# A change to a kernel

A Trainium2 kernel in raw Bass. Each change is traced through the code before it is run; then its result is given, and at the end why.

## The inputs

From the reference program:

~~~python
D_MODEL = 2048
BATCH = 1
SEQ = 256
DEPTH = 1
S5_WIDTH = D_MODEL // 2
S5_GROUP = 16
S5_GROUPS = S5_WIDTH // S5_GROUP
S5_STATE = 64
S5_DT_MIN = 0.001
S5_DT_MAX = 0.1
DN_HEADS = 8
DN_DK = 128
DN_DV = 128
DN_QK_WIDTH = DN_HEADS * DN_DK
DN_V_WIDTH = DN_HEADS * DN_DV
DN_CONV = 4
DN_CHUNK = 64
DN_DT_MIN = 0.001
DN_DT_MAX = 0.1
FFN_DIM = 5632
FFN_CONV = 3
NORM_EPS = 1e-6
OFF_U = S5_WIDTH
OFF_QKV = OFF_U + 2 * DN_QK_WIDTH + DN_V_WIDTH
OFF_Z = OFF_QKV + DN_V_WIDTH
OFF_BETA = OFF_Z + DN_HEADS
OFF_ALPHA = OFF_BETA + DN_HEADS
OFF_GS = OFF_ALPHA + D_MODEL
N_IN = OFF_GS + D_MODEL
SPLITS = [OFF_U, OFF_QKV, OFF_Z, OFF_BETA, OFF_ALPHA, OFF_GS]
GRID_W = 64
CTX_LEN = 256
D_MIX = D_MODEL
D_ATTN = D_MIX // 2
D_RWKV = D_MIX - D_ATTN
HEAD_DIM = 64
N_HEADS_A = D_ATTN // HEAD_DIM
N_KV_HEADS = 4
GQA_GROUP = N_HEADS_A // N_KV_HEADS
WINDOW = 128
BLOCK = 128
BAND = BLOCK + 2 * WINDOW
ROPE_BASE = 10000.0
RWKV_HEAD = 64
N_HEADS_R = D_RWKV // RWKV_HEAD
def setup_inputs(seed=0):
    out = dict(first_inputs(seed))
    for name, value in second_inputs(seed + 1).items():
        if name != "x":
            out[name + "_2"] = value
    return out
def setup_inputs(seed=0):
    import zlib
    import numpy as np
    out = dict(_drawn_inputs(seed))
    spreads = {}
    factors = {'mix_norm_w': 4.271,
     's5_log_dt': 38.352,
     's5_a_re': 64.0,
     's5_a_im': 38.128,
     's5_b_re': 52.584,
     's5_b_im': 54.912,
     's5_c_re': 53.32,
     's5_c_im': 53.736,
     'dn_norm_w': 8.0,
     'ffn_norm_w': 3.855,
     'final_norm_w': 2.742,
     'ada_b_2': 2.781,
     'norm1_g_2': 5.249,
     'norm2_g_2': 26.113,
     'attn_sink_2': 8.0,
     'w_up_2': 13.557,
     'k_k_2': 200.0,
     'k_a_2': 5.173,
     'lnx_g_2': 172.43,
     'lnx_b_2': 200.0,
     'w0_2': 3.664}
    for name, (base, spread) in spreads.items():
        noise = np.random.default_rng([zlib.crc32(name.encode()), seed]).standard_normal(out[name].shape)
        drawn = base * np.exp(spread * noise) if base else spread * noise
        out[name] = jnp.asarray(drawn.astype(out[name].dtype))
    for name, factor in factors.items():
        out[name] = (out[name] * factor).astype(out[name].dtype)
    return out
~~~

## The kernel

This version passes the check below. Parts that the changes do not touch are left out, as marked.

~~~python
import concourse.bass as bass
from concourse import mybir
from contextlib import ExitStack, contextmanager
import numpy as np
F32 = mybir.dt.float32
F32R = mybir.dt.float32r
U32 = mybir.dt.uint32
ALU = mybir.AluOpType
ACT = mybir.ActivationFunctionType
AX = mybir.AxisListType
ds = bass.ds
P = 128
# ... lines 13 to 20 left out
C = 64
NCH = T // C
# ... lines 23 to 33 left out
    def did(self, name):
        assert self.names[self.k % len(self.names)] == name, (self.names[self.k % len(self.names)], name)
        self.k += 1
        return self.sem
    def at(self, i, name):
        return self.sem, i * len(self.names) + (self.names.index(name) + 1)
    def before(self, i, bodies=1):
# ... lines 41 to 55 left out
PARAMS = [("mix_norm", 16), ("ffn_norm", 16), ("final_norm", 16), ("a_re", 32), ("a_im", 32),
          ("log_dt", 32), ("s5_d", 8), ("conv", 96), ("dn_norm", 1), ("a_log", 1), ("dt_bias", 1),
          ("ffn_conv", 264), ("ada_b", 96), ("norm1", 16), ("norm2", 16), ("final2", 16),
          ("sink", 16), ("ts_prev", 28), ("ts_next", 28), ("w0", 16), ("a0", 16), ("k_k", 8),
          ("k_a", 8), ("r_k", 8), ("lnx_g", 8), ("lnx_b", 8)]
COL, _c0 = {}, 0
for _n, _c in PARAMS:
    COL[_n] = _c0
    _c0 += _c
NPAR = _c0
def program(nc, d):
    ctx = ExitStack()
    with ctx:
        base = (nc.sbuf_base + 63) // 64 * 64
        def sb(name, shape, offset, dt=F32):
# ... lines 71 to 79 left out
        par = sb("par", [NPAR], 80)
# ... lines 81 to 95 left out
        def pcol(name, n=0, width=1):
            return par[:, COL[name] + n:COL[name] + n + width]
# ... lines 98 to 138 left out
        d_el = sb("d_el", [2, NCH], H0 + 31.25)
# ... lines 140 to 166 left out
        na = steps("na", "sq0 sq1 sq2 sq3 sqrt")
        nv = steps("nv", "var rec h0 h1 h2 h")
        np_ = steps("np_", "sum")
        sa = steps("split_act", "hi0 hi1 hi2 hi3")
# ... lines 171 to 230 left out
        def norm_act(act, n, x=x):
            for q in range(4):
                act.activation(hf[:, 4 * q:4 * q + 4, :], x[:, 4 * q:4 * q + 4, :], ACT.Square)\
                   .then_inc(na.did(f"sq{q}"), 1)
            act.wait_ge(*nv.at(n, "var"))
            act.activation(rstd[:], var[:], ACT.Sqrt).then_inc(na.did("sqrt"), 1)
        def norm_pe(pe, n):
            for q in range(4):
                pe.wait_ge(*na.at(n, f"sq{q}"))
# ... lines 240 to 242 left out
        def norm_dve(dve, n, w, out, x=x):
# ... lines 244 to 246 left out
            dve.wait_ge(*na.at(n, "sqrt"))
            dve.reciprocal(rstd[:], rstd[:]).then_inc(nv.did("rec"), 1)
            dve.wait_ge(*nv.at(n, "rec"))
# ... lines 250 to 253 left out
        def split_act(act, m, out_hi, n, shift=None):
            for q in range(4):
                act.wait_ge(*nv.at(n, ("h0", "h1", "h2", "h")[q]))
                if shift is None:
                    act.activation(out_hi[:, 4 * q:4 * q + 4, :], hf[:, 4 * q:4 * q + 4, :], ACT.Copy)\
                       .then_inc(sa.did(f"hi{q}"), 1)
                else:
                    for t in range(4 * q, 4 * q + 4):
                        last = act.activation(out_hi[:, t, :], hf[:, t, :], ACT.Identity, bias=shift(t))
                    last.then_inc(sa.did(f"hi{q}"), 1)
        def split_dve(dve, m, out_lo, out_hi, shift=None):
            for q in range(4):
                s = slice(4 * q, 4 * q + 4)
                dve.wait_ge(*sa.at(m, f"hi{q}"))
# ... lines 268 to 279 left out
        def settle(eng):
            eng.sem_inc(settled, 1)
# ... lines 282 to 288 left out
        q_names = " ".join
# ... lines 290 to 298 left out
        l2a = steps("l2_a", "sq sqrt")
        l2v = steps("l2_v", "eps rec mul")
# ... lines 301 to 304 left out
        dna = steps("dn_a", q_names(["k v q e1 bv"] + [f"vn{c}" for c in range(NCH)] + ["sq sqrt"]))
        dnv = steps("dn_v", q_names(
            ["sel df kb el qg kg kd em at aqm aq init"] + [f"ur{c} st{c}" for c in range(NCH)]
            + ["var rec o1 o2"]))
        dnp = steps("dn_p", q_names(
            ["gc eg be kt kk kq vt"] + [f"ks{c} vn{c} o{c} st{c}" for c in range(NCH)] + ["sum"]))
# ... lines 311 to 353 left out
        def ada_columns(pe, block):
            pe.wait_ge(ada_copied, block + 1)
            settle(pe)
# ... lines 357 to 376 left out
        def s5_coef_dve(dve, link):
# ... lines 378 to 385 left out
            for part in (6.28125, 0.0019350051879882812, 3.0199159819567e-07):
                link(dve.scalar_tensor_tensor(w(3), w(4), -part, w(3), ALU.mult, ALU.add))
# ... lines 388 to 398 left out
            link(dve.reciprocal(w(10), w(10)))
# ... lines 400 to 408 left out
        def s5_pool(pool):
            with pool.Fori(0, 8) as i:
                pool.wait_ge(*s5p.before(i))
                settle(pool)
                pool.dma_start(s_bt[:], d["s5_b"][ds(i, 1)].rearrange("a p r n -> p (a r) n")).then_inc(s5_in, 16)
                pool.wait_ge(*s5v.before(i))
                settle(pool)
                pool.dma_start(s_ct[:], d["s5_c"][ds(i, 1)].rearrange("a p q r n -> p (a q) r n")).then_inc(s5_ct_in, 16)
        def s5_act(act):
            with act.Fori(0, 8) as i:
                act.wait_ge(*s5v.before(i))
                act.wait_ge(*s5p.before(i))
                settle(act)
# ... lines 422 to 440 left out
                settle(act)
                act.activation(u[:, ds(i, 1), :], s_y[:], ACT.Gelu).then_inc(s5a.did("gelu"), 1)
                ada_act(act, i * 2 + 1, 1)
        def s5_dve(dve):
# ... lines 445 to 454 left out
            with dve.Fori(0, 8) as i:
# ... lines 456 to 497 left out
                dve.scalar_tensor_tensor(s_y[:], s_u[:], par[:, ds(i + COL["s5_d"], 1)], pa[2][:, 0:T],
# ... lines 499 to 524 left out
        def unit_act(act, n, base_t):
            with act.Fori(0, 4) as i:
                act.wait_ge(*l2v.before(i + 4 * n))
                settle(act)
                act.activation(d_sq[:], qkv[:, ds(i * 2 + base_t, 2), :], ACT.Square).then_inc(l2a.did("sq"), 1)
                act.wait_ge(*l2v.at(i + 4 * n, "eps"))
                act.activation(d_rn[:], d_rn[:], ACT.Sqrt).then_inc(l2a.did("sqrt"), 1)
                if n == 0:
                    ada_act(act, i + 16, 0)
        def unit_pe(pe, n):
            with pe.Fori(0, 4) as i:
                pe.wait_ge(*l2a.at(i + 4 * n, "sq"))
# ... lines 537 to 542 left out
        def unit_dve(dve, n, base_t, scale):
            with dve.Fori(0, 4) as i:
                j = i + 4 * n
                dve.wait_ge(*l2p.at(j, "sum"))
                dve.tensor_scalar(d_rn[:], pa[0][:].rearrange("p (a t) -> p a t", a=2), EPS, scale,
                                  ALU.add, ALU.mult).then_inc(l2v.did("eps"), 1)
                dve.wait_ge(*l2a.at(j, "sqrt"))
                dve.reciprocal(d_rn[:], d_rn[:]).then_inc(l2v.did("rec"), 1)
                dve.wait_ge(*l2v.at(j, "rec"))
# ... lines 552 to 568 left out
        def rows_dve(dve, link):
# ... lines 570 to 577 left out
            for c in range(NCH):
# ... lines 579 to 583 left out
            dve.tensor_tensor(g0.rearrange("p (c t) -> p c t", t=C), gcc[:, :, C - 1:C].broadcast_to([HEADS, NCH, C]),
# ... lines 585 to 649 left out
        def dn_act(act):
            with act.Fori(0, 4) as i:
                act.wait_ge(*dnv.before(i))
                settle(act)
# ... lines 654 to 659 left out
                settle(act)
# ... lines 661 to 666 left out
                for c in range(NCH):
# ... lines 668 to 671 left out
                act.wait_ge(*dnp.at(i, f"st{NCH - 1}"))
                act.activation(d_qg[:], pa[2][:].rearrange("p (a t) -> p a t", a=2), ACT.Square)\
                   .then_inc(dna.did("sq"), 1)
                act.wait_ge(*dnv.at(i, "var"))
                act.activation(d_kg[:], d_kg[:], ACT.Sqrt).then_inc(dna.did("sqrt"), 1)
                ada_act(act, i + ADA_DN, 1)
        def dn_dve(dve):
            def b2(n):
                return pa[n][:].rearrange("p (a t) -> p a t", a=2)
            with dve.Fori(0, 4) as i:
# ... lines 682 to 710 left out
                dve.wait_ge(*dnp.at(i, "kk"))
                dve.tensor_tensor(i_a[:], b4(0), i_a[:], ALU.mult).then_inc(dnv.did("at"), 1)
                dve.tensor_tensor(d_at[:], d_e1[:], bc4(masks[:, 7:8, :]), ALU.mult).then_inc(dnv.did("aqm"), 1)
                dve.wait_ge(*dnv.at(i, "aqm"))
                dve.wait_ge(*dnp.at(i, "kq"))
                dve.tensor_tensor(d_at[:], b4(2), d_at[:], ALU.mult).then_inc(dnv.did("aq"), 1)
                dve.memset(d_s[:], 0.0).then_inc(dnv.did("init"), 1)
                dve.wait_ge(*dnv.at(i, "init"))
                settle(dve)
                invert_dve(dve, i, inv, masks)
                for c in range(NCH):
# ... lines 722 to 725 left out
                    dve.tensor_tensor(d_ur[r], bv, pa[0][r, 0:2 * P].rearrange("p (a n) -> p a n", a=2),
                                      ALU.subtract).then_inc(dnv.did(f"ur{c}"), 1)
# ... lines 728 to 734 left out
                dve.wait_ge(*dna.at(i, "sqrt"))
                dve.reciprocal(d_kg[:], d_kg[:]).then_inc(dnv.did("rec"), 1)
                dve.wait_ge(*dnv.at(i, "rec"))
# ... lines 738 to 742 left out
        def dn_pe(pe):
# ... lines 744 to 748 left out
            with pe.Fori(0, 4) as i:
# ... lines 750 to 757 left out
                each(lambda a, t, m, s: pe.matmul(pa[0][:, m], d_k[:, a, s], d_kb[:, a, s], start=True, stop=True), "kk")
                pe.wait_ge(*dna.at(i, "q"))
                each(lambda a, t, m, s: pe.matmul(pa[2][:, m], d_k[:, a, s], d_q[:, a, s], start=True, stop=True), "kq")
                pe.wait_ge(*dnv.at(i, "kd"))
                each(lambda a, t, m, s: pe.transpose(pa[3][:, m], d_v[:, a, s], ident[:]), "vt")
                pe.wait_ge(*dnv.at(i, "init"))
                settle(pe)
# ... lines 765 to 768 left out
                for c in range(NCH):
# ... lines 770 to 776 left out
                    pe.wait_ge(*dnv.at(i, f"ur{c}"))
                    settle(pe)
# ... lines 779 to 791 left out
                pe.wait_ge(*dna.at(i, "sq"))
# ... lines 793 to 798 left out
        zkv = sb("zkv", [16, T2], A0 + 32)
        zk, zv = zkv[:, 0:8, :], zkv[:, 8:16, :]
        zl = sb("zl", [2, T2], A0 + 64)
        kv = sb("kv", [4, T2], A0 + 68)
        zg = sb("zg", [2, T], A0 + 76)
        zr = sb("zr", [8, T], A0)
        q = sb("q", [8, T], A0 + 8)
        ts0 = sb("ts0", [28], A0 + 78)
        t_cos = sb("t_cos", [T], H0)
        t_sin = sb("t_sin", [T], H0 + 1)
        t_perm = sb("t_perm", [P], H0 + 2)
        t_rot = sb("t_rot", [T], H0 + 2.5)
        t_q = sb("t_q", [T], H0 + 3.5)
        t_s = sb("t_s", [4, T2], H0 + 4.5)
        t_v = sb("t_v", [4, T], H0 + 12.5)
        t_band = sb("t_band", [2, T2], H0 + 16.5)
        t_pt = sb("t_pt", [4, 4, P], H0 + 20.5)
        t_dg = sb("t_dg", [4, P], H0 + 28.5)
        t_st = sb("t_st", [4, 4], H0 + 30.5)
        def pair(name, shape, offset, size):
            return [sb(f"{name}{e}", shape, offset + e * size) for e in range(2)]
        k_s, k_a = pair("k_s", [T2], H0, 2), pair("k_a", [T2], H0 + 4, 2)
        k_kd = sb("k_kd", [T2], H0 + 8)
        k_cs = sb("k_cs", [T2], H0 + 10)
        k_gi = sb("k_gi", [T2], H0 + 12)
        k_gp = sb("k_gp", [T2], H0 + 14)
        j_a, j_t = pair("j_a", [4, P], H0, 2), pair("j_t", [4, P], H0 + 4, 2)
        j_tt, j_p = pair("j_tt", [4, P], H0 + 8, 2), pair("j_p", [4, P], H0 + 12, 2)
        k_kk = sb("k_kk", [T2], H0 + 16)
        k_vt = sb("k_vt", [4, P], H0 + 18)
        k_g, k_bh, k_kh = (pair(n, [T2], H0 + o, 2) for n, o in (("k_g", 20), ("k_bh", 24), ("k_kh", 28)))
        R2, R3, R4, RAW = A0 + 16, A0 + 68, A0 + 78.25, 32
        k_ah = pair("k_ah", [T2], R2, 2)
        k_rh = pair("k_rh", [T], R2 + 4, 1)
        k_nv = pair("k_nv", [2, P], R2 + 6, 1)
        k_ur, k_u, k_S, k_st = (pair(n, [P], R2 + o, 0.5)
                                for n, o in (("k_ur", 8), ("k_u", 9), ("k_S", 10), ("k_st", 11)))
        k_y = sb("k_y", [T], R2 + 12)
        k_x = sb("k_x", [T], R2 + 13)
        k_bo = sb("k_bo", [T], R2 + 14)
        k_ln = sb("k_ln", [T], R2 + 15)
        k_masks = sb("k_masks", [10, P], R3)
        k_bd = sb("k_bd", [P], R3 + 5)
        k_w = sb("k_w", [4, P], R3 + 5.5)
        k_rst = sb("k_rst", [T2], R4)
        k_nt = pair("k_nt", [4, P], R4 + 2.75, 2)
        k_nrm = sb("k_nrm", [T2], R4 + 6.75)
        k_bt, k_kt, k_ab, k_ak = (pair(n, [4, P], RAW + o, 2)
                                  for n, o in (("k_bt", 0), ("k_kt", 4), ("k_ab", 8), ("k_ak", 12)))
        o_hi = sb("o_hi", [KD, T], H0, F32R)
        o_lo = sb("o_lo", [KD, T], H0 + 16, F32R)
        def order(e):
            return range(NCH) if e == 0 else range(NCH - 1, -1, -1)
        xc_in = sem("xc_in")
        mix_set = sem("mix_set")
        att_in, rwk_in = sem("att_in"), sem("rwk_in")
        k_up_in, k_gate_in = sem("k_up_in"), sem("k_gate_in")
        rop = steps("rope_pe", "rot")
        rov = steps("rope_dve", "sin cos add")
        vtp, vta = sem("att_v_pe"), sem("att_v_act")
        ata = steps("att_act", "q p0 p1 p2 p3 e t0 t1 t2 t3 o")
# ... lines 860 to 879 stand in the diff
                               + " ".join(f"im{e}{x} nt{e}{x}" + (f" ab{e}{x} ak{e}{x}" if x == "l" else "")
                                          for e in range(2)) + f" nv0{x} nv1{x} " + ("sum " if x == "c" else "")
                               + turns_of(x, [["ks{e}{x}{c}"], ["u{e}{x}{c}"],
                                              (["y{e}{x}{c}"] if x == "l" else []) + ["st{e}{x}{c}"]])
                               for x in "cl")
                    + " mean gate bonus var")
        k0a, k0v, k0p = steps("k0_act", "sqrt"), steps("k0_dve", "kq sq eps rec kk"), steps("k0_pe", "sum")
        bank = (pa, po)
        jinv = [(sem(f"jinv_pe{e}"), sem(f"jinv_dve{e}"), (j_a[e][:], j_t[e][:], j_tt[e][:], j_p[e][:]), bank[e],
                 "tt" if e == 0 else "t") for e in range(2)]
        def mix_scales(dve, link, row, scale, g):
            link(dve.scalar_tensor_tensor(nscale[:, row, :], scale, 1.0, pcol(g, 0, KD), ALU.add, ALU.mult))
        def project2(pe):
            def piece(rnd, k, o, half, wide, turn):
                tiles = [(s, half * 8 + s) for s in range(8)]
                if not wide:
                    return products(pe, rnd, k, tiles, o % 4, h_hi, h_lo, half == 0, half == 1, turn)
                if turn is not None:
                    pe.wait_ge(free[o % 4], turn)
                pe.wait_ge(lo_ready, rnd * 8 + k + 1)
                for n, (s, t) in enumerate(tiles):
                    hi, lo = (w[:, k % 4, s * P:s * P + P] for w in (w_hi, w_lo))
                    for w, ctx_in, lat_in, last in ((lo, hc_hi, h_hi, False), (hi, hc_lo, h_lo, False),
                                                    (hi, hc_hi, h_hi, True)):
                        first = half == 0 and n == 0 and w is lo
                        end = half == 1 and n == 7 and last
                        pe.matmul(po[o % 4][:, 0:T], w, ctx_in[:, t, :], start=first, stop=False,
                                  skip_group_check=True)
                        mm = pe.matmul(po[o % 4][:, T:T2], w, lat_in[:, t, :], start=False, stop=end,
                                       skip_group_check=True)
                return mm
            def part(rounds, r_off, wide):
                with pe.Fori(0, rounds) as i:
                    for k in range(8):
                        turn = i + (TURN0["w_in2"] + r_off) if k % 2 == 0 else None
                        piece(i + (ROUND0["w_in2"] + r_off), k, k // 2, k % 2, wide(k // 2), turn).then_inc(used, 1)
            part(5, 0, lambda o: True)
            part(1, 5, lambda o: o < 2)
            part(4, 6, lambda o: False)
        def shifted(dve, out, src, n, wide, at, inc):
            if wide:
                out, src = (v.rearrange("p (s t) -> p s t", s=2) for v in (out, src))
                a, b = (slice(None), slice(1, T)), (slice(None), slice(0, T - 1))
            else:
                a, b = (slice(1, T),), (slice(0, T - 1),)
            P0 = (slice(None),)
            dve.tensor_scalar(out, src, ts0[:, n], None, ALU.mult).then_inc(shift_sum, 1)
            dve.wait_ge(shift_sum, at + 1)
            dve.scalar_tensor_tensor(out[P0 + a], src[P0 + b], par[:, ds_of(COL["ts_prev"], n)], out[P0 + a],
                                     ALU.mult, ALU.add).then_inc(shift_sum, 1)
            dve.wait_ge(shift_sum, at + 2)
            dve.scalar_tensor_tensor(out[P0 + b], src[P0 + a], par[:, ds_of(COL["ts_next"], n)], out[P0 + b],
                                     ALU.mult, ALU.add).then_inc(inc, 1)
        shift_sum = sem("shift_sum")
        def ds_of(col, n):
            return ds(n.start + col, 1) if not isinstance(n, slice) else slice(col + n.start, col + n.start + 1)
        def rope_pe(pe, n0, tile, count):
            for j in range(count):
                pe.wait_ge(*rov.before(n0 + j))
                pe.matmul(pa[0][:, 0:T], t_perm[:], tile(j), start=True, stop=True).then_inc(rop.did("rot"), 1)
# ... lines 940 to 960 left out
        def att_pe(pe, g):
            with pe.Fori(0, 4) as i:
# ... lines 963 to 965 left out
                settle(pe)
# ... lines 967 to 984 left out
        def att_act(act, g):
            with act.Fori(0, 4) as i:
                b = i + 4 * g
                act.wait_ge(*ata.before(b))
                settle(act)
# ... lines 990 to 1000 left out
                settle(act)
                act.activation(q[:, ds(b, 1), :], po[0][:, 0:T], ACT.Copy).then_inc(ata.did("o"), 1)
        def att_dve(dve, g):
            with dve.Fori(0, 4) as i:
                b = i + 4 * g
                sink = par[:, ds(b * 2 + COL["sink"], 2)].unsqueeze(2).broadcast_to([P, 2, 2])
# ... lines 1007 to 1022 left out
                dve.reciprocal(st[2], st[2]).then_inc(atv.did("r"), 1)
# ... lines 1024 to 1027 left out
        def ffn_up_act(act, phase, f, round_act):
            def body(i, rnd, k):
# ... lines 1030 to 1037 left out
                if k % 4 == 3:
                    act.wait_ge(ff_prod, j + (KF * f + 1))
                    settle(act)
                    act.activation(f_hi[:, ds(j, 1), :], conv_v[:], ACT.Copy).then_inc(ff_hi, 1)
            round_act(act, phase, 22, body)
        def ffn_up_dve(dve, phase, f, round_dve, conv):
            def body(i, rnd, k):
                o, j = k // 2, i * 2 + k // 4
                w = lambda n: par[:, ds(i * 4 + (COL["ffn_conv"] + 88 * n + o), 1)]
# ... lines 1047 to 1079 left out
                    rnd = i * 3 + (ROUND0[phase] + q // 8)
                    if q % 6 == 5:
                        o = q // 6
                        xt = x[:, ds(i * 4 + o, 1), :]
                        dve.wait_ge(used, rnd * 8 + q % 8 + 1)
                        if f:
                            dve.scalar_tensor_tensor(xt, po[o][:, 0:T], mod[:, ds(i * 4 + (80 + o), 1)], xt,
                                                     ALU.mult, ALU.add).then_inc(free[o], 1)
                        else:
                            dve.tensor_tensor(xt, po[o][:, 0:T], xt, ALU.add).then_inc(free[o], 1)
                    if not final or q + LOOK < 24:
                        split_lo(dve, rnd, q % 8 + LOOK, down_width(q + LOOK))
            with dve.Fori(0, 3 if final else 4) as i:
                body(i, False)
            if final:
                body(3, True)
        def half(a):
            return slice(64 * a, 64 * a + 64)
        def off(x):
            return 0 if x == "c" else T
        def rk_pool(pool):
            def load(j, n, landed):
                pool.dma_start(k_w[:, n:n + 2], d["rk_w"][ds(j, 1), :, n:n + 2, :].rearrange("a p n c -> p (a n) c"))\
                    .then_inc(landed, 16)
            load(0, 0, k_up_in)
            load(0, 2, k_gate_in)
            with pool.Fori(1, 8) as j:
                pool.wait_ge(*rkp.at(j - 1, "a1"))
                settle(pool)
                load(j, 0, k_up_in)
                pool.wait_ge(*rkp.before(j))
                settle(pool)
                load(j, 2, k_gate_in)
        def rk_act(act):
            with act.Fori(0, 8) as j:
                def then(ins, name):
                    ins.then_inc(rka.did(name), 1)
                    act.wait_ge(*rka.at(j, name))
                for e in range(2):
                    act.wait_ge(*rkp.at(j, f"s{e}"))
                    settle(act)
                    then(act.activation(k_s[e][:], bank[e][0][:], ACT.Sigmoid, bias=par[:, ds(j + (COL["w0"] + 8 * e), 1)]),
                         f"s{e}")
                    act.wait_ge(*rkp.at(j, f"a{e}"))
                    settle(act)
                    then(act.activation(k_a[e][:], bank[e][1][:], ACT.Sigmoid, bias=par[:, ds(j + (COL["a0"] + 8 * e), 1)]),
                         f"a{e}")
                act.wait_ge(*rkp.at(j, "vt"))
                then(act.activation(k_vt[:], b4(3), ACT.Copy), "vt")
                for e in range(2):
                    act.wait_ge(*rkv.at(j, f"sm{e}"))
                    then(act.activation(k_g[e][:], k_cs[:], ACT.Exp, scale=-DECAY), f"g{e}")
                    then(act.activation(k_gi[:], k_cs[:], ACT.Exp, scale=DECAY), f"gi{e}")
                    then(act.activation(k_gp[:], k_gp[:], ACT.Exp, scale=-DECAY), f"gp{e}")
                    act.wait_ge(*rkp.at(j, f"bt{e}"))
                    then(act.activation(k_bt[e][:], quarters(bank[e][2]), ACT.Copy), f"bt{e}")
                    act.wait_ge(*rkp.at(j, f"kt{e}"))
                    then(act.activation(k_kt[e][:], quarters(bank[e][3]), ACT.Copy), f"kt{e}")
                for x in "cl":
                    for e in range(2):
# ... lines 1140 to 1154 stand in the diff
                then(act.activation(k_ln[:], k_y[:], ACT.Square), "sq2")
                act.wait_ge(*rkv.at(j, "eps2"))
                then(act.activation(k_ln[:], k_ln[:], ACT.Sqrt), "sqrt2")
        def first_keys_dve(dve):
            dve.tensor_scalar(k_kk[:], zk[:, 0, :], pcol("k_k"), None, ALU.mult).then_inc(k0v.did("kq"), 1)
            dve.wait_ge(*k0v.at(0, "kq"))
            dve.tensor_tensor(k_nrm[:], k_kk[:], k_kk[:], ALU.mult).then_inc(k0v.did("sq"), 1)
            dve.wait_ge(*k0p.at(0, "sum"))
            dve.tensor_scalar(k_nrm[:], pa[2][:], 1e-12, None, ALU.max).then_inc(k0v.did("eps"), 1)
            dve.wait_ge(*k0a.at(0, "sqrt"))
            dve.reciprocal(k_nrm[:], k_nrm[:]).then_inc(k0v.did("rec"), 1)
            dve.wait_ge(*k0v.at(0, "rec"))
            dve.tensor_tensor(k_kk[:], k_kk[:], k_nrm[:], ALU.mult).then_inc(k0v.did("kk"), 1)
            dve.wait_ge(*k0v.at(0, "kk"))
        def rk_dve(dve):
            with dve.Fori(0, 8) as j:
                def then(ins, name):
                    ins.then_inc(rkv.did(name), 1)
                    dve.wait_ge(*rkv.at(j, name))
                def signal(ins, name):
                    ins.then_inc(rkv.did(name), 1)
                def scale(name, e=0):
                    return par[:, ds(j + (COL[name] + 8 * e), 1)]
                def tile(v, lat=False):
                    w = v[:, ds(j, 1), T:T2] if lat else v[:, ds(j, 1), :]
                    return w.rearrange("p a t -> p (a t)")
                dve.wait_ge(*rkp.before(j))
                signal(dve.tensor_copy(k_bh[1][:], tile(zv)), "vs")
                for e in range(2):
                    dve.wait_ge(*rka.at(j, f"s{e}"))
                    if e:
                        dve.wait_ge(*rka.at(j, "gi0"))
                    s, b = (k_s[e][:], k_cs[:]) if e == 0 else (k_s[e][:, ::-1], k_cs[:, ::-1])
                    then(dve.tensor_tensor_scan(b, k_rst[:], s, 0.0, ALU.mult, ALU.add), f"cs{e}")
                    signal(dve.tensor_tensor(k_gp[:], k_cs[:], k_s[e][:], ALU.subtract), f"sm{e}")
                    dve.wait_ge(*rka.at(j, f"a{e}"))
                    then(dve.tensor_scalar(k_kd[:], k_a[e][:], 1.0, scale("k_a"), ALU.subtract, ALU.mult), f"t{e}")
                    then(dve.scalar_tensor_tensor(k_kd[:], k_kd[:], 1.0, tile(zk), ALU.add, ALU.mult), f"kd{e}")
                    then(dve.tensor_tensor(k_bh[e][:], k_kk[:], k_a[e][:], ALU.mult), f"b0{e}")
                    dve.wait_ge(*rka.at(j, f"gp{e}"))
                    signal(dve.tensor_tensor(k_bh[e][:], k_bh[e][:], k_gi[:], ALU.mult), f"b1{e}")
                    signal(dve.tensor_tensor(k_kh[e][:], k_kd[:], k_gi[:], ALU.mult), f"kh{e}")
                    signal(dve.tensor_tensor(k_ah[e][:], k_kk[:], k_gp[:], ALU.mult), f"ah{e}")
# ... lines 1198 to 1203 stand in the diff
                        dve.wait_ge(*rkp.at(j, f"im{e}{x}"))
                        signal(dve.tensor_tensor(j_a[e][:], quarters(bank[e][0]), bc4(k_masks[:, 6:7, :]), ALU.mult),
                               f"im{e}{x}")
                        dve.wait_ge(*rkp.at(j, f"nt{e}{x}"))
                        signal(dve.tensor_tensor(k_nt[e][:], quarters(bank[e][1]), bc4(k_masks[:, m:m + 1, :]), ALU.mult),
                               f"nt{e}{x}")
                        if x == "l":
                            m = bc4(k_masks[:, m + 1:m + 2, :])
                            dve.wait_ge(*rkp.at(j, f"ab{e}{x}"))
                            signal(dve.tensor_tensor(k_ab[e][:], quarters(bank[e][2]), m, ALU.mult), f"ab{e}{x}")
                            dve.wait_ge(*rkp.at(j, f"ak{e}{x}"))
                            signal(dve.tensor_tensor(k_ak[e][:], quarters(bank[e][3]), m, ALU.mult), f"ak{e}{x}")
# ... lines 1216 to 1226 stand in the diff
                        settle(dve)
                    invert_dve(dve, j * 2 + (x == "l"), jinv, k_masks)
                    for s in range(NCH):
                        for e in range(2):
                            c = order(e)[s]
                            r, n = half(c % 2), c // 2
                            dve.wait_ge(*rkp.at(j, f"ks{e}{x}{c}"))
                            dve.wait_ge(*rka.at(j, f"nv{e}{x}"))
                            signal(dve.tensor_tensor(k_ur[e][r], k_nv[e][r, n, :], bank[e][0][r, 0:P], ALU.subtract),
                                   f"ur{e}{x}{c}")
                        for e in range(2):
                            c = order(e)[s]
                            end = off(x) + c * C + (C - 1 if e == 0 else 0)
                            g = k_g[e][:, end:end + 1]
                            dve.wait_ge(*rkp.at(j, f"st{e}{x}{c}"))
                            then(dve.scalar_tensor_tensor(k_st[e][:], bank[e][3][:, 0:P], g, k_bd[:], ALU.mult, ALU.mult),
# ... lines 1243 to 1251 stand in the diff
                dve.wait_ge(*rka.at(j, "y0"))
                then(dve.tensor_tensor(k_y[:], po[2][:, 0:T], k_y[:], ALU.add), "y1")
                dve.wait_ge(*rkp.at(j, "mean"))
                then(dve.scalar_tensor_tensor(k_y[:], pa[0][:, 0:T], -1.0 / 64, k_y[:], ALU.mult, ALU.add), "yc")
                dve.wait_ge(*rkp.at(j, "var"))
                then(dve.tensor_scalar(k_ln[:], pa[0][:, 0:T], 1.0 / 64, 64e-5, ALU.mult, ALU.add), "eps2")
                dve.wait_ge(*rka.at(j, "sqrt2"))
                then(dve.reciprocal(k_ln[:], k_ln[:]), "rec2")
                then(dve.tensor_tensor(k_y[:], k_y[:], k_ln[:], ALU.mult), "n1")
                then(dve.tensor_scalar(k_y[:], k_y[:], scale("lnx_g"), scale("lnx_b"), ALU.mult, ALU.add), "n2")
                dve.wait_ge(*rkp.at(j, "bonus"))
                then(dve.tensor_tensor(k_x[:], pa[2][:, 0:T], tile(zv, True), ALU.mult), "bv")
                then(dve.tensor_tensor(k_y[:], k_y[:], k_x[:], ALU.add), "add")
                then(dve.tensor_tensor(tile(zr), pa[1][:, 0:T], k_y[:], ALU.mult), "out")
        def rk_pe(pe):
            with pe.Fori(0, 8) as j:
                pe.wait_ge(k_up_in, j * 16 + 16)
                pe.wait_ge(*rkv.before(j))
                settle(pe)
                for e in range(2):
                    for n in range(2):
                        pe.matmul(bank[e][n][:], k_w[half(e), n, :], zl[half(e), n, :], start=True, stop=True)\
                          .then_inc(rkp.did("sa"[n] + str(e)), 1)
                pe.wait_ge(*rkv.at(j, "vs"))
                for n in range(4):
                    mm = pe.transpose(pa[3][:, n * P:n * P + P], k_bh[1][:, n * P:n * P + P], ident[:])
                mm.then_inc(rkp.did("vt"), 1)
                for e in range(2):
                    pe.wait_ge(*rkv.at(j, f"b1{e}"))
                    for n in range(4):
                        mm = pe.transpose(bank[e][2][:, n * P:n * P + P], k_bh[e][:, n * P:n * P + P], ident[:])
                    mm.then_inc(rkp.did(f"bt{e}"), 1)
                    pe.wait_ge(*rkv.at(j, f"kh{e}"))
                    if e == 0:
                        pe.wait_ge(*rka.at(j, "vt"))
                    for n in range(4):
                        mm = pe.transpose(bank[e][3][:, n * P:n * P + P], k_kh[e][:, n * P:n * P + P], ident[:])
                    mm.then_inc(rkp.did(f"kt{e}"), 1)
                pe.wait_ge(*rkv.at(j, "bo1"))
                pe.wait_ge(*rka.at(j, "kt1"))
                for x in "cl":
                    if x == "l":
                        pe.wait_ge(*rkv.at(j, "rh1"))
                    for a in range(2):
                        for e in range(2):
                            lhs, rhs = (k_bh[e], k_ah[e]) if e == 0 else (k_ah[e], k_bh[e])
                            products_of = [("im", lhs, rhs), ("nt", k_kh[e], k_ah[e])]
                            if x == "l":
                                products_of += [("ab", k_bh[e], k_rh[e]), ("ak", k_kh[e], k_rh[e])]
                            if a:
                                pe.wait_ge(*rkp.at(j, f"head{e}{x}"))
                            for out, (name, w, m) in zip(bank[e], products_of):
                                for n in range(2):
                                    at = slice(off(x) + n * P, off(x) + n * P + P)
                                    r_at = slice(n * P, n * P + P) if m is k_rh[e] else at
                                    o = (2 * a + n) * P
                                    mm = pe.matmul(out[:, o:o + P], w[half(a), at], m[half(a), r_at],
                                                   start=True, stop=True)
                                if a:
                                    mm.then_inc(rkp.did(f"{name}{e}{x}"), 1)
                            if a == 0:
                                mm.then_inc(rkp.did(f"head{e}{x}"), 1)
                    for e in range(2):
                        pe.wait_ge(*rkv.at(j, f"nt{e}{x}"))
                        for a in range(2):
                            for n in range(2):
                                o = n * P + 64 * a
                                mm = pe.matmul(bank[e][1][:, o:o + 64], k_nt[e][:, 2 * a + n, :],
                                               k_vt[:, n + (2 if x == "l" else 0), half(a)], start=True, stop=True)
                        mm.then_inc(rkp.did(f"nv{e}{x}"), 1)
                    if x == "c":
# ... lines 1323 to 1329 stand in the diff
                    settle(pe)
                    n_inv = j * 2 + (x == "l")
                    invert_pe(pe, n_inv, jinv)
                    for s in range(NCH):
                        for e in range(2):
                            c = order(e)[s]
                            r = half(c % 2)
                            if s == 0:
                                pe.wait_ge(jinv[e][1], n_inv * 17 + 17)
                            else:
                                pe.wait_ge(*rkv.at(j, f"sb{e}{x}{order(e)[s - 1]}"))
                            pe.matmul(bank[e][0][r, 0:P], k_ah[e][:, off(x) + c * C:off(x) + c * C + C], k_S[e][:],
                                      start=True, stop=True).then_inc(rkp.did(f"ks{e}{x}{c}"), 1)
                        for e in range(2):
                            c = order(e)[s]
                            r, n = half(c % 2), c // 2
                            inv_t = (j_tt, j_t)[e][e]
                            pe.wait_ge(*rkv.at(j, f"ur{e}{x}{c}"))
                            settle(pe)
                            for a in range(2):
                                mm = pe.matmul(bank[e][1][r, half(a)], inv_t[r, 2 * a + n, r], k_ur[e][r, half(a)],
                                               start=True, stop=True)
                            mm.then_inc(rkp.did(f"u{e}{x}{c}"), 1)
                        for e in range(2):
                            c = order(e)[s]
                            r, n = half(c % 2), c // 2
                            blk = n + (2 if x == "l" else 0)
                            pe.wait_ge(*rka.at(j, f"u{e}{x}{c}"))
                            if x == "l":
                                o = slice(c * C, c * C + C)
                                y = bank[e][2]
                                pe.matmul(y[:, o], k_S[e][:], k_rh[e][:, o], start=True, stop=False)
                                for a in range(2):
                                    pe.matmul(y[half(a), o], k_u[e][r, half(a)], k_ab[e][r, 2 * a + n, r],
                                              start=False, stop=False)
                                    mm = pe.matmul(y[half(a), o], k_vt[r, blk, half(a)], k_ak[e][r, 2 * a + n, r],
                                                   start=False, stop=True)
                                mm.then_inc(rkp.did(f"y{e}{x}{c}"), 1)
                            pe.matmul(bank[e][3][:, 0:P], k_bt[e][r, blk, :], k_u[e][r], start=True, stop=False)
                            pe.matmul(bank[e][3][:, 0:P], k_kt[e][r, blk, :], k_vt[r, blk, :], start=False, stop=True)\
                              .then_inc(rkp.did(f"st{e}{x}{c}"), 1)
                pe.wait_ge(*rkv.at(j, "y1"))
                pe.matmul(pa[0][:, 0:T], k_bd[:], k_y[:], start=True, stop=True).then_inc(rkp.did("mean"), 1)
                pe.wait_ge(k_gate_in, j * 16 + 16)
                pe.matmul(pa[1][:, 0:T], k_w[:, 2, :], zg[:, 0, :], start=True, stop=False)
                pe.matmul(pa[1][:, 0:T], k_w[0:32, 3, :], zg[0:32, 1, :], start=False, stop=True)\
                  .then_inc(rkp.did("gate"), 1)
                pe.matmul(pa[2][:, 0:T], k_bd[:], k_bo[:], start=True, stop=True).then_inc(rkp.did("bonus"), 1)
                pe.wait_ge(*rka.at(j, "sq2"))
                pe.matmul(pa[0][:, 0:T], k_bd[:], k_ln[:], start=True, stop=True).then_inc(rkp.did("var"), 1)
        def after_rwkv(sp):
            sp.wait_ge(*rkp.before(8))
            sp.wait_ge(*rka.before(8))
            sp.wait_ge(*rkv.before(8))
        def block2_sp(sp):
            load_phase(sp, "w_in2", "w_in2", 10)
            load_phase(sp, "w_out2", "w_out2", 4, between=after_rwkv)
            load_phase(sp, "ffn_up2", "ffn_up2", 22)
            load_down(sp, "ffn_down2", "ffn_down2")
            sp.wait_ge(*nv.at(6, "h"))
# ... lines 1390 to 1402 left out
        def block2_act(act, round_act):
# ... lines 1404 to 1410 left out
            def on_kv(i, rnd, k):
                if k % 2:
                    act.wait_ge(used, rnd * 8 + k + 1)
                    settle(act)
                    act.activation(kv[:, ds(k // 2, 1), :], po[k // 2][:], ACT.Copy).then_inc(free[k // 2], 1)
            def on_q(i, rnd, k):
                if k % 2:
                    act.wait_ge(used, rnd * 8 + k + 1)
                    settle(act)
# ... lines 1420 to 1433 left out
            act.wait_ge(*k0v.at(0, "eps"))
            act.activation(k_nrm[:], k_nrm[:], ACT.Sqrt).then_inc(k0a.did("sqrt"), 1)
            rk_act(act)
            act.wait_ge(*rkv.before(8))
            for n, src in enumerate((q, zr)):
                for m in range(2):
                    s = slice(8 * n + 4 * m, 8 * n + 4 * m + 4)
                    act.activation(o_hi[:, s, :], src[:, 4 * m:4 * m + 4, :], ACT.Copy).then_inc(sa.did(f"hi{2 * n + m}"), 1)
# ... lines 1442 to 1449 left out
        def block2_dve(dve, round_dve, conv):
# ... lines 1451 to 1497 left out
            for n, src in enumerate((q, zr)):
                for m in range(2):
                    s = slice(8 * n + 4 * m, 8 * n + 4 * m + 4)
                    dve.wait_ge(*sa.at(4, f"hi{2 * n + m}"))
# ... lines 1502 to 1518 left out
        def block2_pe(pe):
# ... lines 1520 to 1534 left out
            pe.wait_ge(*k0v.at(0, "sq"))
            pe.matmul(pa[2][:], k_bd[:], k_nrm[:], start=True, stop=True).then_inc(k0p.did("sum"), 1)
            pe.wait_ge(*k0v.at(0, "eps"))
# ... lines 1538 to 1569 left out
        def _(sp):
            sp.dma_start(cv[:], d["c"]).then_inc(cv_in, 16)
            sp.dma_start(par[:], d["params"]).then_inc(par_in, 16)
# ... lines 1573 to 1591 left out
        def _(act):
# ... lines 1593 to 1612 left out
            def on_u(i, rnd, k):
                if k % 2:
                    act.wait_ge(used, rnd * 8 + k + 1)
                    settle(act)
# ... lines 1617 to 1619 left out
            def on_qkv(i, rnd, k):
                def silu(o):
                    act.wait_ge(*freed("w_in", i, 4, o, 2))
                    settle(act)
# ... lines 1624 to 1629 left out
            def on_z(i, rnd, k):
                if k % 2:
                    act.wait_ge(used, rnd * 8 + k + 1)
                    settle(act)
# ... lines 1634 to 1636 left out
            def on_gate(i, rnd, k):
                if k % 2:
                    act.wait_ge(used, rnd * 8 + k + 1)
                    settle(act)
# ... lines 1641 to 1662 left out
            def on_merge(i, rnd, k):
                act.wait_ge(*mrg_v.at(i * 8 + k, "sum"))
                o = ds(i * 8 + k, 1)
                settle(act)
# ... lines 1667 to 1678 left out
        def _(dve):
# ... lines 1680 to 1697 left out
            def conv(dve, out, bank, w, taps, at):
                src = po[bank]
                ins = dve.tensor_scalar(out, src[:, 0:T], w(taps - 1), None, ALU.mult)
                for n, j in enumerate(range(taps - 2, -1, -1)):
# ... lines 1702 to 1704 left out
                    ins = dve.scalar_tensor_tensor(out[:, s:T], src[:, 0:T - s], w(j), out[:, s:T],
                                                   ALU.mult, ALU.add)
                return ins
            def on_qkv(i, rnd, k):
                if k % 2:
# ... lines 1710 to 1712 left out
                    w = lambda j: par[:, ds(i * 4 + (COL["conv"] + 24 * j + o), 1)]
# ... lines 1714 to 1808 left out
def paired(t, order):
    n, p, w = t.shape
    return np.ascontiguousarray(t[order].reshape(n // 2, 2, p, w).transpose(0, 2, 1, 3).reshape(n // 2, p, 2 * w))
# ... lines 1812 to 1820 left out
    before = same & (t[:, None] < t[None, :])
# ... lines 1822 to 1885 left out
def block2_layout(a, out, parts):
# ... lines 1887 to 1914 left out
    parts.update({
# ... lines 1916 to 1920 left out
        "k_k": cols(g["k_k"][0]), "k_a": cols(g["k_a"][0]), "r_k": cols(g["r_k"][0]),
# ... lines 1922 to 1949 left out
~~~

## The check

Each version is built for the chip and then run in the instruction-level simulator with its race detector on. The run must end, and the outputs must be finite and agree with the reference within bounds. A version can fail by a data race, a semaphore race, a deadlock, NaN or inf, wrong values, a read of memory that it has not written, or a refusal by the build. The simulator fills memory that was never written with NaN and refuses most reads of bytes that still belong to an earlier tile.

## Change 1, to the kernel above

~~~diff
--- before.py
+++ after.py
@@ -860,20 +860,20 @@
         atv = steps("att_dve", "s0 s1 s2 s3 m0 m1 m2 m3 c n d den r g0 g1 g2 g3")
         atp = steps("att_pe", "s0 s1 s2 s3 t0 t1 t2 t3 o")
         low_a = sem("low_act")
-        def turns_of(x, names):
-            return " ".join(n.format(e=e, x=x, c=order(e)[s]) for s in range(NCH) for group in names
-                            for e in range(2) for n in group)
+        def turns_of(x, names, after=""):
+            return " ".join(" ".join(n.format(e=e, x=x, c=order(e)[s]) for group in names for e in range(2) for n in group)
+                            + " " + after.format(s=s) for s in range(NCH))
         rka = steps("rk_a", "s0 a0 s1 a1 vt "
                     + " ".join(f"g{e} gi{e} gp{e} bt{e} kt{e}" for e in range(2)) + " "
-                    + " ".join(f"nv0{x} nv1{x} " + turns_of(x, [["u{e}{x}{c}"]]) + (" sqrt" if x == "c" else "") for x in "cl")
+                    + " ".join(f"nv0{x} nv1{x} " + ("sqrt " if x == "c" else "") + turns_of(x, [["u{e}{x}{c}"]]) for x in "cl")
                     + " y0 sq2 sqrt2")
         rkv = steps("rk_v", "vs "
                     + " ".join(f"cs{e} sm{e} t{e} kd{e} b0{e} b1{e} kh{e} ah{e} bo{e}" for e in range(2))
-                    + " bo2 "
+                    + " bo2 kq sq "
                     + " ".join((" ".join(f"im{e}{x} nt{e}{x}" + (f" ab{e}{x} ak{e}{x}" if x == "l" else "")
-                                         for e in range(2))) + (" init kq sq eps " if x == "c" else " ")
-                               + turns_of(x, [["ur{e}{x}{c}"], ["sa{e}{x}{c}", "sb{e}{x}{c}"]])
-                               + (" rec kk rh0 rh1" if x == "c" else "") for x in "cl")
+                                         for e in range(2))) + (" init eps " if x == "c" else " ")
+                               + turns_of(x, [["ur{e}{x}{c}"], ["sa{e}{x}{c}", "sb{e}{x}{c}"]], "rec{s}" if x == "c" else "")
+                               + (" kk rh0 rh1" if x == "c" else "") for x in "cl")
                     + " y1 yc eps2 rec2 n1 n2 bv add out")
         rkp = steps("rk_p", "s0 a0 s1 a1 vt bt0 kt0 bt1 kt1 "
                     + " ".join(f"head0{x} head1{x} "
@@ -1140,15 +1140,15 @@
                         act.wait_ge(*rkp.at(j, f"nv{e}{x}"))
                         act.activation(k_nv[e][:], bank[e][1][:, 0:T].rearrange("p (n c) -> p n c", n=2), ACT.Copy)\
                            .then_inc(rka.did(f"nv{e}{x}"), 1)
+                    if x == "c":
+                        act.wait_ge(*rkv.at(j, "eps"))
+                        act.activation(k_nrm[:], k_nrm[:], ACT.Sqrt).then_inc(rka.did("sqrt"), 1)
                     for s in range(NCH):
                         for e in range(2):
                             c = order(e)[s]
                             r = half(c % 2)
                             act.wait_ge(*rkp.at(j, f"u{e}{x}{c}"))
                             act.activation(k_u[e][r], bank[e][1][r, 0:P], ACT.Copy).then_inc(rka.did(f"u{e}{x}{c}"), 1)
-                    if x == "c":
-                        act.wait_ge(*rkv.at(j, "eps"))
-                        act.activation(k_nrm[:], k_nrm[:], ACT.Sqrt).then_inc(rka.did("sqrt"), 1)
                 act.wait_ge(*rkp.at(j, f"y0l{NCH - 1}"))
                 then(act.activation(k_y[:], pa[2][:, 0:T], ACT.Copy), "y0")
                 act.wait_ge(*rkv.at(j, "yc"))
@@ -1198,6 +1198,9 @@
                     bo = k_bo if e == 0 else k_x
                     then(dve.scalar_tensor_tensor(bo[:], k_kd[:, T:T2], scale("r_k"), tile(zr), ALU.mult, ALU.mult), f"bo{e}")
                 then(dve.tensor_tensor(k_bo[:], k_bo[:], k_x[:], ALU.add), "bo2")
+                then(dve.tensor_scalar(k_kk[:], zkv[:, ds(j + 1, 1), :].rearrange("p a t -> p (a t)"),
+                                       par[:, ds(j + (COL["k_k"] + 1), 1)], None, ALU.mult), "kq")
+                signal(dve.tensor_tensor(k_nrm[:], k_kk[:], k_kk[:], ALU.mult), "sq")
                 for x in "cl":
                     for e in range(2):
                         m = 6 + 2 * e
@@ -1216,11 +1219,6 @@
                     if x == "c":
                         dve.memset(k_S[0][:], 0.0)
                         dve.memset(k_S[1][:], 0.0).then_inc(rkv.did("init"), 1)
-                        dve.wait_ge(*rkv.at(j, "init"))
-                        settle(dve)
-                        then(dve.tensor_scalar(k_kk[:], zkv[:, ds(j + 1, 1), :].rearrange("p a t -> p (a t)"), par[:, ds(j + (COL["k_k"] + 1), 1)], None, ALU.mult),
-                             "kq")
-                        signal(dve.tensor_tensor(k_nrm[:], k_kk[:], k_kk[:], ALU.mult), "sq")
                         dve.wait_ge(*rkp.at(j, "sum"))
                         dve.tensor_scalar(k_nrm[:], pa[2][:], 1e-12, None, ALU.max).then_inc(rkv.did("eps"), 1)
                         dve.wait_ge(*rkv.at(j, "eps"))
@@ -1243,9 +1241,12 @@
                                  f"sa{e}{x}{c}")
                             signal(dve.scalar_tensor_tensor(k_S[e][:], k_S[e][:], g, k_st[e][:], ALU.mult, ALU.add),
                                    f"sb{e}{x}{c}")
+                        if x == "c":
+                            part = k_nrm[:, s * P:s * P + P]
+                            dve.wait_ge(*rka.at(j, "sqrt"))
+                            signal(dve.reciprocal(part, part), f"rec{s}")
                     if x == "c":
-                        dve.wait_ge(*rka.at(j, "sqrt"))
-                        then(dve.reciprocal(k_nrm[:], k_nrm[:]), "rec")
+                        dve.wait_ge(*rkv.at(j, f"rec{NCH - 1}"))
                         signal(dve.tensor_tensor(k_kk[:], k_kk[:], k_nrm[:], ALU.mult), "kk")
                         for e in range(2):
                             signal(dve.tensor_tensor(k_rh[e][:], tile(zr), k_g[e][:, T:T2], ALU.mult), f"rh{e}")
@@ -1323,7 +1324,7 @@
                         pe.wait_ge(*rkv.at(j, "sq"))
                         pe.matmul(pa[2][:], k_bd[:], k_nrm[:], start=True, stop=True).then_inc(rkp.did("sum"), 1)
                     if x == "c":
-                        pe.wait_ge(*rkv.at(j, "eps"))
+                        pe.wait_ge(*rkv.at(j, "init"))
                     else:
                         pe.wait_ge(*rkv.at(j, "ak1l"))
                     pe.wait_ge(*rka.at(j, f"nv1{x}"))
~~~

### Trace

1. The diff, hunk by hunk.
- `turns_of` is regrouped per turn `s` and gains an `after` suffix.
- `rka`: `sqrt` moves from behind the `u` turns of "c" to behind `nv1c`.
- `rkv`: `kq sq` move to behind `bo2`. `init eps` stay after the masks. The single `rec` becomes `rec{s}`, one per turn of "c".
- ACT: the in-place Sqrt on `k_nrm` moves ahead of the `u` copies.
- DVE: the `k_kk` product and the `k_nrm` square move up. The wait on `init` and a `settle(dve)` go away.
- DVE: the reciprocal of `k_nrm` is cut into slices of P columns, one at the end of each turn.
- PE: before the inversion in "c", the wait on `eps` becomes a wait on `init`.

2. Order of names against order of code. With T = 256 (the reference's SEQ) and `NCH = T // C`, there are 4 chunks. The same count follows from `k_nrm` holding T2 = 512 columns in slices of P = 128. For `rkv`, one turn gives `ur0 ur1`, then `sa0 sb0 sa1 sb1`, then `rec{s}`. The code issues the two `ur`, then per e the `then(... sa)` and `signal(... sb)`, then the reciprocal. They agree. For `rka`, `nv0c nv1c sqrt u...` agrees with the moved activation. An empty `after` leaves doubled spaces; the splitting inside `steps` is left out, so nothing is concluded from that.

3. Counts of `rkv` for one body.
- `vs` is 1. Nine names for each of two e reach 19. `bo2 kq sq` are 20, 21, 22.
- Masks of "c" reach 26. `init` is 27, `eps` 28.
- Turn 0: six names to 34, `rec0` 35. Turn 1: `rec1` 42. Turn 2: `rec2` 49. Turn 3: `rec3` 56.
- `kk rh0 rh1` are 57 to 59. Masks of "l" reach 67, and 24 turn names reach 91.
- The tail `y1 yc eps2 rec2 n1 n2 bv add out` is 92 to 100.

The name `rec2` stands twice: at 49, from `"rec{s}"` with s = 2, and at 95, from the unchanged tail `" y1 yc eps2 rec2 n1 n2 bv add out"`.

4. Does the duplicate matter to `did`? It checks `self.names[self.k % len(self.names)] == name`. At position 49 the expected name is `rec2`, and at 95 it is `rec2` again. Both calls pass the assertion. The printed builder lines raise nothing here; whether `steps` tests for unique names is in lines left out.

5. Does it matter to `at`? It returns `i * len(self.names) + (self.names.index(name) + 1)`, and `index` yields the first occurrence. So `rkv.at(j, "rec2")` is 100j + 49, never 100j + 95. The users of that name are:
- In the "c" turn, `signal(dve.reciprocal(part, part), f"rec{s}")` does not wait. The later wait names `rec{NCH - 1}`, which is `rec3`, unique, at 56. That one is sound.
- In the tail, `then(dve.reciprocal(k_ln[:], k_ln[:]), "rec2")` increments and then runs `dve.wait_ge(*rkv.at(j, "rec2"))`, now a wait for 100j + 49.

6. The tail by hand. Before the reciprocal, `then(... "eps2")` has waited for 100j + 94. For j = 0 the semaphore is at least 94 when the wait for 49 is met; for j = 3 it is at least 394 against 349; for j = 7 at least 794 against 749. The wait passes at once every time, before the reciprocal has incremented to 95.

The next instruction is `then(dve.tensor_tensor(k_y[:], k_y[:], k_ln[:], ALU.mult), "n1")`, which reads all of `k_ln` that the reciprocal has just been issued to write. Between them stands only the spent wait. `act.wait_ge(*rkv.at(j, "eps2"))` and `sqrt2` come earlier and order only the ACT writes of `k_ln`.

7. Is issue order on the VectorE queue enough for this read after write? The Trainium skill's VectorE page states that the DRAIN does not make a same-engine read after write safe, and that the tail of a freshly written tile was measured stale with no semaphore between two consecutive ops. No other instruction lies between the reciprocal and `n1`. So the write and the read of `k_ln` are unordered in every body. This suspicion holds.

8. Moved writes of `k_kk` and `k_nrm`. The readers of `k_kk` in the body ahead of `kq` are `b0{e}`, waited, and `ah{e}`, a `signal`, the last of them `ah1`. The waits of `then` on `bo1` and `bo2` stand behind `ah1` in one queue and on one counter, and VectorE's queue is strict FIFO, so `kq` at 21 follows the read. `k_nrm` was last read by `kk` of the body before, long passed. `sq` reads `k_kk` after the `then` of `kq`. `k_kk` at H0 + 16 ends at H0 + 18, clear of `j_p` (H0 + 12 to 16) and of `k_vt`. `k_nrm` begins at R4 + 6.75, where `k_nt` ends. Closed.

9. Sqrt and sliced reciprocal. ACT waits on `eps` before Sqrt; DVE waits on `rka` `sqrt` before each slice. The slices are disjoint and cover 0 to 512. `kk` waits for `rec3` at 56, so earlier slices on the same queue are counted too. No cycle appears: `eps` needs `sum`, which needs `sq` at 22 and PE work that does not need `sqrt`. Closed.

10. The PE wait on `init` in place of `eps`. The matmul `sum` writes `pa[2]`, which is `bank[0][2]`, and DVE's `eps` reads it. Could `invert_pe` write that bank before `eps` has read? `invert_dve` runs after DVE's wait on `eps`, so any PE write that first waits on `jinv_dve` is ordered. The body of `invert_pe`, and so the bank and waits of its first product, are left out. This stays open, and if it fails it is an unordered PSUM access as well.

11. The removed wait on `init` on DVE. The zeroed `k_S` is read by DVE in `sb`, after the wait on `eps` at 28, which is above 27. PE's `ks` follows its own wait on `init`. Both memsets sit in front of that increment on one FIFO queue. Closed.

12. Weighing. The certain fault is the repeated name `rec2`: the tail's wait drops from 95 to 49 and leaves the reciprocal of `k_ln` and the product `n1` unordered in all eight bodies, on every schedule. The inversion's early start is only possible and of the same kind. Nothing printed stalls or refuses the kernel. The forecast is a data race on `k_ln`.

Verdict before the run: it fails with a data race (chance of passing: 4 in 100).

### Result

The version failed with a data race.

~~~text
RaceCondition: Single-core race (core 0)
READ(k_ln_190) without proper synchronization with prior op WRITE(k_ln_190) which is DVE instruction #2523, but this READ is only synchronized with DVE instructions through #2522.
Prior Instruction I-7186 : DVE Reciprocal wait:S[rk_a]>=R[DVE_tmp_7183] out=[dt.float32@k_ln_190_set:[[256, 128], [1, 256]]] in=[dt.float32@k_ln_190_set:[[256, 128], [1, 256]]]  update:S[rk_v]++1
Current Instruction I-7190 : DVE TensorTensor wait:S[rk_v]>=R[DVE_tmp_7187] out=[dt.float32@k_y_187_set:[[256, 128], [1, 256]]] in=[dt.float32@k_y_187_set:[[256, 128], [1, 256]], dt.float32@k_ln_190_set:[[256, 128], [1, 256]]] op=AluOpType.mult  update:S[rk_v]++1
~~~

## Trying a fix

Steps 3 to 7 found this: instruction #2523 is the reciprocal of `k_ln`, and I-7190 is `n1`, synchronized only through #2522. The tail's `rec2` resolves to 49 instead of 95. Renaming that tail entry and its only printed use restores the wait and keeps the slices.

~~~diff
--- before.py
+++ after.py
@@ -875,5 +875,5 @@
                                + turns_of(x, [["ur{e}{x}{c}"], ["sa{e}{x}{c}", "sb{e}{x}{c}"]], "rec{s}" if x == "c" else "")
                                + (" kk rh0 rh1" if x == "c" else "") for x in "cl")
-                    + " y1 yc eps2 rec2 n1 n2 bv add out")
+                    + " y1 yc eps2 recy n1 n2 bv add out")
         rkp = steps("rk_p", "s0 a0 s1 a1 vt bt0 kt0 bt1 kt1 "
                     + " ".join(f"head0{x} head1{x} "
@@ -1258,5 +1258,5 @@
                 then(dve.tensor_scalar(k_ln[:], pa[0][:, 0:T], 1.0 / 64, 64e-5, ALU.mult, ALU.add), "eps2")
                 dve.wait_ge(*rka.at(j, "sqrt2"))
-                then(dve.reciprocal(k_ln[:], k_ln[:]), "rec2")
+                then(dve.reciprocal(k_ln[:], k_ln[:]), "recy")
                 then(dve.tensor_tensor(k_y[:], k_y[:], k_ln[:], ALU.mult), "n1")
                 then(dve.tensor_scalar(k_y[:], k_y[:], scale("lnx_g"), scale("lnx_b"), ALU.mult, ALU.add), "n2")
~~~

`recy` occurs once at position 95, so `then` waits for 100j + 95 before `n1` reads `k_ln`. The count stays 100 per body, and `rec3` still guards `kk`. A left-out use of the old name is unlikely. The remaining risk is the earlier PE start on `init` against the read of `pa[2]`; the first body's "c" inversion comes before the reported instruction and drew no message, which makes a pass likely. Chance of passing: 88 in 100.

The patched version passed the check.

The pass confirms that a wait for `recy` at 95 orders `n1` behind the reciprocal of `k_ln`. It cures the fault and gives up nothing of the change: the moved names, the earlier Sqrt and the four slices stay. Renaming `rec{s}` at its three printed places would mend it too. That no left-out line uses the old tail name was a guess. The build bears it out only for `did`, whose assertion would refuse the old name at 95. A left-out `at` with `rec2` would still build, since that name stands at 49, and the pass shows only that the simulator found no fault from one. The patched version was not run on a chip.

## Why change 1 failed

The deciding rule comes from the printed `at`: it uses `self.names.index(name) + 1`, so a repeated name always means its first place, while `did` accepts both places because each expects that name.

In the kernel before the change the name in "c" was plain `rec`, so `rec2` was unique and the tail's wait asked for its own increment.

A chip is exposed too: the VectorE page of the Trainium skill reports stale data for a same-engine read after write with no semaphore, though this exact pair was not run there.

The trace in hindsight. The forecast was right, and steps 3 and 5 to 7 hold.

The runs settle the doubts of steps 2 and 4: the doubled spaces and the repeated name got through the build. Step 10 rested on the left-out body of `invert_pe`. The patched version keeps the PE wait on `init` and passed, so the simulator found no race there; its effect on a chip was not run.

To carry over. When a change adds formatted names to a step list whose waits are looked up by first index, expand every name over its loop and check it against the rest of the list. A duplicate can satisfy the order assertion and still lower a later wait.
